# A change to a kernel

A Trainium2 kernel in Tile for eight cores. Each change is traced through the code before it is run; then its result is given, and at the end why.

## The inputs

From the reference program:

~~~python
D_MODEL = 2048
BATCH = 1
SEQ = 256
DEPTH = 1
F32 = jnp.float32
CHUNK = 64
N_META = 16
N_MIXERS = 3
CONV_WIDTH = 31
MLA_HEADS = D_MODEL // 128
MLA_Q_LORA = D_MODEL // 4
MLA_KV_LORA = D_MODEL // 8
MLA_NOPE = 128
MLA_ROPE = 64
MLA_V = 128
ROPE_THETA = 10000.0
Q_BLOCK = 128
HGRN_HEAD_DIM = 128
HGRN_HEADS = D_MODEL // HGRN_HEAD_DIM
HGRN_BLOCK = 16
N_EXPERTS = 32
N_GROUPS = 4
EXPERTS_PER_GROUP = N_EXPERTS // N_GROUPS
TOP_K = 2
EXPERT_FF = D_MODEL // 4
MOE_BLOCK = 256
DEEPNORM_ALPHA = (2 * DEPTH) ** 0.25
DEEPNORM_BETA = (8 * DEPTH) ** -0.25
N_CONV_LAYERS = len(range(0, DEPTH, N_MIXERS))
N_MLA_LAYERS = len(range(1, DEPTH, N_MIXERS))
N_HGRN_LAYERS = len(range(2, DEPTH, N_MIXERS))
LN_EPS = 1e-5
RMS_EPS = 1e-6
kernel_name = 'hybrid_chunk_causal_conv_mla_hgrn2_moe'
~~~

The reference program's inputs, by name, type and shape, before any split over the cores:

~~~text
x: bfloat16 [1, 256, 2048]
meta_tokens: bfloat16 [16, 2048]
ln_mix_g: bfloat16 [1, 2048]
ln_mix_b: bfloat16 [1, 2048]
ln_ffn_g: bfloat16 [1, 2048]
ln_ffn_b: bfloat16 [1, 2048]
conv_pw1_w: bfloat16 [1, 2048, 4096]
conv_pw1_b: bfloat16 [1, 4096]
conv_dw_w: bfloat16 [1, 31, 2048]
conv_dw_b: bfloat16 [1, 2048]
conv_ln_g: bfloat16 [1, 2048]
conv_ln_b: bfloat16 [1, 2048]
conv_pw2_w: bfloat16 [1, 2048, 2048]
conv_pw2_b: bfloat16 [1, 2048]
mla_wdq: bfloat16 [0, 2048, 512]
mla_q_norm_g: bfloat16 [0, 512]
mla_wuq: bfloat16 [0, 512, 3072]
mla_wdkv: bfloat16 [0, 2048, 320]
mla_kv_norm_g: bfloat16 [0, 256]
mla_wukv: bfloat16 [0, 256, 4096]
mla_wo: bfloat16 [0, 2048, 2048]
hgrn_w_in: bfloat16 [0, 2048, 8192]
hgrn_lb_logits: bfloat16 [1, 2048]
hgrn_norm_g: bfloat16 [0, 128]
hgrn_wo: bfloat16 [0, 2048, 2048]
router_w: bfloat16 [2048, 32]
router_b: bfloat16 [32]
moe_w_gate: bfloat16 [1, 32, 2048, 512]
moe_w_up: bfloat16 [1, 32, 2048, 512]
moe_w_down: bfloat16 [1, 32, 512, 2048]
~~~

## The kernel

This version passes the check below.

~~~python
import contextlib
from concourse import bass, mybir
from concourse.replica_groups import PhysicalAddress, get_dma_mask_from_physical, logical_to_physical_core_id
BF = mybir.dt.bfloat16
F32 = mybir.dt.float32
AF = mybir.ActivationFunctionType
ALU = mybir.AluOpType
AX = mybir.AxisListType
CORES = ("core_a", "core_b", "hbm")
D = 2048
T = 256
L = 272
NM = 16
KT = 16
W = 31
FF = 512
C = 64
ALPHA = 2.0 ** 0.25
LN_EPS = 1e-5
NA = 31
NB = 28
HOLD = 82
class Bump:
    def __init__(self, pool):
        self.pool, self.at = pool, 0
    def tile(self, shape, dtype, name):
        n = 2 if dtype == BF else 4
        for x in shape[1:]:
            n *= x
        t = self.pool.tile(shape, dtype, name=name, offset=self.at)
        self.at += -(-n // 32) * 32
        return t
def input_shard_spec():
    return {
        "conv_dw_w": (None, None, CORES),
        "conv_dw_b": (None, CORES),
        "conv_ln_g": (None, CORES),
        "conv_ln_b": (None, CORES),
        "conv_pw2_w": (None, None, CORES),
        "conv_pw2_b": (None, CORES),
        "moe_w_gate": (None, CORES, None, None),
        "moe_w_up": (None, CORES, None, None),
        "moe_w_down": (None, CORES, None, None),
    }
def kernel(tc, ins, outs):
    nc = tc.nc
    V, S, G, PE, SP = nc.vector, nc.scalar, nc.gpsimd, nc.tensor, nc.sync
    out = outs[0]
    with (
        tc.sbuf_pool(name="keep", bufs=1) as keep,
        tc.sbuf_pool(name="wa", bufs=NA) as wa,
        tc.sbuf_pool(name="moe", bufs=2) as moe,
        tc.sbuf_pool(name="spare", bufs=4) as spare,
        tc.psum_pool(name="ps", bufs=8) as psum,
        contextlib.ExitStack() as outer,
    ):
        def ps(name, shape=(128, 512), dt=F32):
            return psum.tile(list(shape), dt, tag="ps", name=name)
        every0 = keep.tile([128, 8, 4], F32, name="every0")
        ex1 = keep.tile([128, 4096], BF, name="ex1")
        ex2 = keep.tile([128, 4096], BF, name="ex2")
        every2 = keep.tile([128, 8, 2, 34], F32, name="every2")
        every1 = ex1[:].rearrange("p (r c t) -> p r c t", r=8, c=2)
        everyh = [ex2[:, t * 2048:(t + 1) * 2048].rearrange("p (r f) -> p r f", r=8) for t in range(2)]
        every3 = ex2[:].rearrange("p (h r f) -> p h r f", h=2, r=8)
        cst = keep.tile([128, 104], F32, name="cst")
        identb = keep.tile([128, 128], BF, name="identb")
        identf = keep.tile([128, 128], F32, name="identf")
        onesb = keep.tile([128, 128], BF, name="onesb")
        mhalf = keep.tile([128, 2], F32, name="mhalf")
        upper = keep.tile([128, 128], BF, name="upper")
        iota_s = keep.tile([128, C], F32, name="iota_s")
        iota8 = keep.tile([128, 8], F32, name="iota8")
        red = keep.tile([128, 2, 32], BF, name="red")
        own = keep.tile([128, 2, 32], BF, name="own")
        quad = keep.tile([128, 128], F32, name="quad")
        epsr = keep.tile([1, 130], F32, name="epsr")
        bsel = keep.tile([4, 128], BF, name="bsel")
        lnv = keep.tile([128, 4, 512], BF, name="lnv")
        gcon = keep.tile([128, 32], F32, name="gcon")
        bcon = keep.tile([128, 32], F32, name="bcon")
        rbias = keep.tile([128, 32], BF, name="rbias")
        msf = keep.tile([128, 2, 34], F32, name="msf")
        sgt = keep.tile([128, 2, 2, 128], BF, name="sgt")
        G.memset(identf[:], 0.0)
        G.affine_select(out=identf[:], in_=identf[:], compare_op=ALU.not_equal, fill=1.0, base=0,
                        pattern=[[-1, 128]], channel_multiplier=1)
        V.tensor_copy(identb[:], identf[:])
        V.memset(onesb[:], 1.0)
        wide = keep.tile([128, 512], BF, name="wide")
        V.memset(wide[:], 0.0)
        G.memset(mhalf[:], -0.5)
        with tc.collective(
            replica_groups=[list(range(8))],
            shared_outs=[every0[:], ex1[:], ex2[:], every2[:]],
            sems=12,
        ) as cc:
            def send(i, dst, src, acq=None, **kw):
                inc = cc.remote_dma_broadcast_einops(dst, src, remote_sem=cc.sems[i], **kw)
                cc.wait_inc(cc.sems[i], inc, acquire=[acq if acq is not None else dst])
            slot_no, hold = [0], []
            def chunks(srcs):
                i = slot_no[0] % (NA + NB)
                first = slot_no[0] < NA + NB
                slot_no[0] += 1
                wt = (wa if i < NA else wb).tile([128, 2, 512], BF, tag="w", name=f"w{slot_no[0]}")
                if first:
                    for h in range(2):
                        load = SP.dma_start(out=wt[:, h], in_=srcs[h * 128:(h + 1) * 128, :])
                        if 2 * i + h == HOLD:
                            tc.add_manual_dep(load.ins, hold[0].ins.name, mybir.DependencyInfo(
                                mybir.DependencyClass.Sync, mybir.DependencyReason.DATA), reason="lets the sends pass")
                elif srcs.shape[1] == 512:
                    SP.dma_start(out=wt[:], in_=srcs.rearrange("(h p) f -> p h f", p=128))
                else:
                    SP.dma_start(out=wt[:].rearrange("p h f -> p (h f)").rearrange("p (k f) -> p k f", f=256),
                                 in_=srcs.rearrange("(k p) f -> p k f", p=128))
                return wt
            if True:
                cl = outer.enter_context(tc.sbuf_pool(name="cl", bufs=1))
                conv, late = Bump(cl), Bump(cl)
                early_cm = tc.sbuf_pool(name="early", bufs=1)
                early = early_cm.__enter__()
                xin = early.tile([128, 2, D], BF, name="xin")
                meta = early.tile([NM, D], BF, name="meta")
                w1 = early.tile([128, KT, 2, 256], BF, name="w1")
                w2 = conv.tile([128, KT, 256], BF, name="w2")
                sm = early.tile([68, 128], BF, name="sm")
                sm2 = early.tile([36, 128], BF, name="sm2")
                rw = conv.tile([128, KT, 32], BF, name="rw")
                gb2 = conv.tile([128, 2, KT], BF, name="gb2")
                rwo = conv.tile([128, 2, 32], BF, name="rwo")
                vec4 = conv.tile([4, 4, 512], BF, name="vec4")
                hres = conv.tile([128, 2, T], F32, name="hres")
                msh = conv.tile([128, 2, T], BF, name="msh")
                grw = conv.tile([128, 2, 32], F32, name="grw")
                xres = conv.tile([128, 2, T], BF, name="xres")
                b2 = conv.tile([128, T], BF, name="b2")
                for c in range(2):
                    S.dma_start(out=sm[c * 31:(c + 1) * 31, :], in_=ins["conv_dw_w"][0, :, c * 128:(c + 1) * 128])
                S.dma_start(out=xin[:, 0], in_=ins["x"][0, 0:128, :])
                S.dma_start(out=xin[:, 1], in_=ins["x"][0, 128:256, :])
                pid = SP.partition_id()
                for ag in range(2):
                    SP.dma_start(out=sm[62 + 2 * ag:64 + 2 * ag, :],
                                 in_=ins["conv_pw1_b"][0, bass.ds(pid * 256 + ag * D, 256)].rearrange("(c p) -> c p", p=128))
                SP.dma_start(out=sm[66:68, :], in_=ins["conv_dw_b"][0, :].rearrange("(c p) -> c p", p=128))
                SP.dma_start(out=meta[:], in_=ins["meta_tokens"][:, :])
                G.dma_start(out=sm2[0:2, :], in_=ins["conv_ln_g"][0, :].rearrange("(c p) -> c p", p=128))
                G.dma_start(out=sm2[2:4, :], in_=ins["conv_ln_b"][0, :].rearrange("(c p) -> c p", p=128))
                G.dma_start(out=sm2[4:20, :], in_=ins["ln_mix_g"][0, :].rearrange("(c p) -> c p", p=128))
                G.dma_start(out=sm2[20:36, :], in_=ins["ln_mix_b"][0, :].rearrange("(c p) -> c p", p=128))
                for kk in range(4):
                    for ag in range(2):
                        SP.dma_start(
                            out=w1[:, kk * 4:(kk + 1) * 4, ag, :],
                            in_=ins["conv_pw1_w"][0, kk * 512:(kk + 1) * 512, bass.ds(pid * 256 + ag * D, 256)].rearrange(
                                "(k p) f -> p k f", p=128),
                        )
                    if kk == 1:
                        SP.dma_start(out=b2[:], in_=ins["conv_pw2_b"][0, :].partition_broadcast(128))
                        SP.dma_start(out=rwo[:], in_=ins["router_w"][bass.ds(pid * 256, 256), :].rearrange(
                            "(c p) e -> p c e", p=128))
                for kk in range(4):
                    SP.dma_start(out=w2[:, kk * 4:(kk + 1) * 4],
                                 in_=ins["conv_pw2_w"][0, kk * 512:(kk + 1) * 512, :].rearrange("(k p) f -> p k f", p=128))
                    if kk < 2:
                        SP.dma_start(
                            out=xres[:, kk],
                            in_=ins["x"][0, :, bass.ds(pid * 256, 256)].rearrange("(s t p) f -> t s p f", t=2, p=16)[kk])
                    elif kk == 2:
                        SP.dma_start(out=rbias[:], in_=ins["router_b"][:].partition_broadcast(128))
                G.memset(upper[:], 0.0)
                G.affine_select(out=upper[:], in_=upper[:], compare_op=ALU.is_gt, fill=1.0, base=1,
                                pattern=[[-1, 128]], channel_multiplier=1)
                G.iota(iota_s[:], pattern=[[1, C]], base=0, channel_multiplier=0, allow_small_or_imprecise_dtypes=True)
                G.iota(iota8[:], pattern=[[1, 8]], base=0, channel_multiplier=0, allow_small_or_imprecise_dtypes=True)
                G.memset(bsel[:], 1.0)
                G.affine_select(out=bsel[:], in_=bsel[:], compare_op=ALU.is_ge, fill=0.0, base=0,
                                pattern=[[1, 128]], channel_multiplier=-32)
                G.affine_select(out=bsel[:], in_=bsel[:], compare_op=ALU.is_ge, fill=0.0, base=31,
                                pattern=[[-1, 128]], channel_multiplier=32)
                G.dma_start(out=rw[:], in_=ins["router_w"][:, :].rearrange("(p k) e -> p k e", k=KT))
                G.dma_start(out=gb2[:, 0], in_=ins["ln_mix_g"][0, :].rearrange("(p k) -> p k", k=KT))
                G.dma_start(out=gb2[:, 1], in_=ins["ln_mix_b"][0, :].rearrange("(p k) -> p k", k=KT))
                for i, n in enumerate(["ln_mix_g", "ln_mix_b", "ln_ffn_g", "ln_ffn_b"]):
                    G.dma_start(out=vec4[:, i, :], in_=ins[n][0, :].rearrange("(b f) -> b f", f=512))
                pwarm = ps("pwarm")
                sgd = early.tile([128, 1], F32, name="sgd")
                S.activation(sgd[:], mhalf[:, 0:1], AF.Sigmoid)
                for i in range(6):
                    PE.matmul(pwarm[:], lhsT=onesb[:], rhs=wide[:], start=True, stop=True)
                xT = early.tile([128, KT, L], BF, name="xT")
                for g0 in range(0, KT, 3):
                    n = min(3, KT - g0)
                    tp = ps(f"tp{g0}", (128, 3, L), BF)
                    for i in range(n):
                        k = g0 + i
                        cs = slice(k * 128, (k + 1) * 128)
                        PE.transpose(tp[:, i, 16:144], xin[:, 0, cs], identb[:])
                        PE.transpose(tp[:, i, 144:272], xin[:, 1, cs], identb[:])
                        PE.transpose(tp[:, i, 0:16], meta[:, cs], identb[0:16, 0:16])
                    if (g0 // 3) % 2 == 0:
                        V.tensor_copy(xT[:, g0:g0 + n, :], tp[:, 0:n, :])
                    else:
                        S.copy(xT[:, g0:g0 + n, :], tp[:, 0:n, :])
                    if g0 == 3:
                        tps = ps("tps", (128, 68), BF)
                        PE.transpose(tps[:], sm[:], identb[0:68, 0:68])
                        V.tensor_copy(cst[:, 0:68], tps[:])
                dg = early.tile([128, 2 * W, 128], BF, name="dg")
                for j in range(2 * W):
                    dj, sj = dg[:, j, :], cst[:, j:j + 1]
                    if j % 8 in (2, 6):
                        G.tensor_scalar(out=dj, in0=identb[:], scalar1=sj, scalar2=None, op0=ALU.mult)
                    elif j % 8 in (0, 4):
                        S.activation(dj, identb[:], AF.Copy, scale=sj)
                    else:
                        V.tensor_scalar(out=dj, in0=identb[:], scalar1=sj, scalar2=None, op0=ALU.mult)
                u = early.tile([128, 2, 14 + L], BF, name="u")
                G.memset(u[:, :, 0:14], 0.0)
                p1 = [[ps(f"p1_{ag}{c}", (128, L)) for c in range(2)] for ag in range(2)]
                lag = 5
                for kk in range(KT + lag):
                    for c, k in ((0, kk), (1, kk - lag)):
                        if 0 <= k < KT:
                            for ag in range(2):
                                PE.matmul(p1[ag][c][:], lhsT=w1[:, k, ag, c * 128:(c + 1) * 128], rhs=xT[:, k, :],
                                          start=(k == 0), stop=(k == KT - 1))
                sg = early.tile([128, 2, L], F32, name="sg")
                for c in range(2):
                    S.activation(sg[:, c], p1[1][c][:], AF.Sigmoid, bias=cst[:, 64 + c:65 + c])
                    V.scalar_tensor_tensor(out=u[:, c, 14:14 + L], in0=p1[0][c][:], scalar=cst[:, 62 + c:63 + c],
                                           in1=sg[:, c], op0=ALU.add, op1=ALU.mult)
                tps2 = ps("tps2", (128, 36), BF)
                PE.transpose(tps2[:], sm2[:], identb[0:36, 0:36])
                V.tensor_copy(cst[:, 68:104], tps2[:])
                v = conv.tile([128, 2, T], F32, name="v")
                vv = conv.tile([128, 2, 2, T], BF, name="vv")
                pst = ps("pst", (128, 2, 2))
                for c in range(2):
                    pc = ps(f"pc{c}", (128, T))
                    for j in range(W):
                        PE.matmul(pc[:], lhsT=dg[:, c * W + j, :], rhs=u[:, c, j:j + T], start=(j == 0), stop=(j == W - 1))
                    S.activation(vv[:, c, 1], pc[:], AF.Square, bias=cst[:, 66 + c:67 + c])
                    V.tensor_scalar(out=v[:, c], in0=pc[:], scalar1=cst[:, 66 + c:67 + c], scalar2=None, op0=ALU.add)
                    V.tensor_copy(vv[:, c, 0], v[:, c])
                    for q in (1, 0):
                        for t in range(2):
                            PE.matmul(pst[:, q, t:t + 1], lhsT=vv[:, c, q, t * 128:(t + 1) * 128], rhs=onesb[:, 0:1],
                                      start=(c == 0 and q == 1 and t == 0), stop=(c == 1), skip_group_check=True)
                early_cm.__exit__(None, None, None)
                wb = outer.enter_context(tc.sbuf_pool(name="wb", bufs=NB, reuse_waits="tile"))
                srow = conv.tile([128, 4], F32, name="srow")
                V.tensor_copy(srow[:], pst[:].rearrange("p q t -> p (q t)"))
                send(0, every0[:], srow[:], repeat="R p f -> S p R f")
                css = conv.tile([128, 4], F32, name="css")
                order = tc.manual_schedule(engines={mybir.EngineType.PE, mybir.EngineType.DVE})
                order.__enter__()
                V.tensor_reduce(out=css[:], in_=every0[:].rearrange("p r f -> p f r"), axis=AX.X, op=ALU.add)
                cs = conv.tile([128, 2, 2], F32, name="cs")
                cv = conv.tile([128, 2], F32, name="cv")
                V.tensor_scalar(out=cs[:, 0], in0=css[:, 0:2], scalar1=1.0 / D, scalar2=None, op0=ALU.mult)
                V.tensor_tensor(out=cv[:], in0=css[:, 0:2], in1=css[:, 0:2], op=ALU.mult)
                V.scalar_tensor_tensor(out=cv[:], in0=css[:, 2:4], scalar=float(D), in1=cv[:], op0=ALU.mult, op1=ALU.subtract)
                V.tensor_scalar(out=cv[:], in0=cv[:], scalar1=1.0 / D / D, scalar2=LN_EPS, op0=ALU.mult, op1=ALU.add)
                G.tensor_tensor(out=cs[:, 1], in0=cv[:], in1=mhalf[:], op=ALU.pow)
                pbb = ps("pbb", (128, 2, T))
                for q in range(2):
                    for t in range(2):
                        PE.matmul(pbb[:, q, t * 128:(t + 1) * 128], lhsT=cs[:, q, t:t + 1].to_broadcast([128, 128]),
                                  rhs=identf[:], start=(q == 0 and t == 0), stop=True, skip_group_check=True)
                dlt = conv.tile([128, 2, T], F32, name="dlt")
                for c in range(2):
                    V.tensor_tensor(out=dlt[:, c], in0=v[:, c], in1=pbb[:, 0], op=ALU.subtract)
                for c in range(2):
                    V.tensor_tensor(out=dlt[:, c], in0=dlt[:, c], in1=pbb[:, 1], op=ALU.mult)
                act = conv.tile([128, 2, T], BF, name="act")
                sg2 = conv.tile([128, 2, T], F32, name="sg2")
                for c in range(2):
                    gsc, bsc = cst[:, 68 + c:69 + c], cst[:, 70 + c:71 + c]
                    S.activation(sg2[:, c], dlt[:, c], AF.Sigmoid, bias=bsc, scale=gsc)
                    V.tensor_scalar(out=dlt[:, c], in0=dlt[:, c], scalar1=gsc, scalar2=bsc, op0=ALU.mult, op1=ALU.add)
                for c in range(2):
                    V.tensor_tensor(out=act[:, c].rearrange("q (t s p) -> q s t p", t=2, p=16),
                                    in0=dlt[:, c].rearrange("q (s t p) -> q s t p", t=2, p=16),
                                    in1=sg2[:, c].rearrange("q (s t p) -> q s t p", t=2, p=16), op=ALU.mult)
                order.__exit__(None, None, None)
                send(1, every1[:], act[:], repeat="R p c t -> S p R c t")
                for i in range(12):
                    PE.matmul(pwarm[:], lhsT=act[:, 0, 0:128], rhs=wide[:], start=True, stop=True)
                for t in range(2):
                    V.scalar_tensor_tensor(out=hres[:, t], in0=xres[:, t], scalar=ALPHA, in1=b2[:], op0=ALU.mult, op1=ALU.add)
                pidv = V.partition_id()
                gmix = cst[:, 72:88]
                gown = conv.tile([128, 2], F32, name="gown")
                V.tensor_copy(gown[:], cst[:, bass.ds(pidv * 2 + 72, 2)])
                for c in range(2):
                    V.tensor_scalar(out=grw[:, c], in0=rwo[:, c], scalar1=gown[:, c:c + 1], scalar2=None, op0=ALU.mult)
                pg = ps("pgcon", (128, 2, 32))
                for i in range(2):
                    for k in range(KT):
                        PE.matmul(pg[:, i], lhsT=gb2[:, i, k:k + 1].to_broadcast([128, 128]), rhs=rw[:, k, :],
                                  start=(k == 0), stop=(k == KT - 1))
                V.tensor_copy(gcon[:], pg[:, 0])
                V.tensor_copy(bcon[:], pg[:, 1])
                for c in range(2):
                    V.scalar_tensor_tensor(out=grw[:, c], in0=gcon[:], scalar=-1.0 / D, in1=grw[:, c], op0=ALU.mult, op1=ALU.add)
                V.memset(red[:], 0.0)
                V.memset(own[:], 0.0)
                red16 = conv.tile([128, 16], F32, name="red16")
                V.tensor_reduce(out=red16[:], in_=identf[:].rearrange("m (r p) -> m p r", p=16), axis=AX.X, op=ALU.add)
                for t in range(2):
                    V.tensor_copy(red[:, t, t * 16:(t + 1) * 16], red16[:])
                    V.tensor_copy(own[:, t, t * 16:(t + 1) * 16], identb[:, bass.ds(pidv * 16, 16)])
                q32 = conv.tile([128, 32], F32, name="q32")
                V.tensor_reduce(out=q32[:], in_=identf[:].rearrange("m (b j) -> m j b", j=32), axis=AX.X, op=ALU.add)
                V.tensor_scalar(out=quad[:].rearrange("m (b j) -> m b j", j=32),
                                in0=q32[:].unsqueeze(1).to_broadcast([128, 4, 32]), scalar1=0.25, scalar2=None, op0=ALU.mult)
                V.memset(epsr[:, 0:128], 1.0)
                V.memset(epsr[:, 128:129], 0.0)
                V.memset(epsr[:, 129:130], LN_EPS)
                for i in range(4):
                    pl = ps(f"plnv{i}")
                    PE.matmul(pl[:], lhsT=bsel[:], rhs=vec4[:, i, :], start=True, stop=True)
                    S.copy(lnv[:, i], pl[:])
                hp = conv.tile([128, 2, T], F32, name="hp")
                hsq = conv.tile([128, 2, T], F32, name="hsq")
                pms, phs = [], []
                for t in range(2):
                    pm = ps(f"pm{t}", (128, T))
                    for k in range(KT):
                        lh = every1[:, k // 2, k % 2, t * 128:(t + 1) * 128]
                        PE.matmul(pm[:], lhsT=lh, rhs=w2[:, k, :], start=(k == 0), stop=(k == KT - 1))
                    pms.append(pm)
                for t in range(2):
                    pm = pms[t]
                    V.scalar_tensor_tensor(out=hp[:, t], in0=pm[:], scalar=1.0, in1=hres[:, t], op0=ALU.mult, op1=ALU.add,
                                           accum_out=msf[:, t, 0:1])
                    S.activation(hsq[:, t], hp[:, t], AF.Square, accum_out=msf[:, t, 1:2])
                    V.tensor_copy(msh[:, t], hp[:, t])
                    send(2 + t, everyh[t][:], msh[:, t], repeat="R p f -> S p R f")
                    ph = ps(f"ph{t}", (128, 2, 128))
                    for c in range(2):
                        PE.transpose(ph[:, c], hp[:, t, c * 128:(c + 1) * 128], identf[:])
                    phs.append(ph)
                for t in range(2):
                    ph = phs[t]
                    hT = conv.tile([128, 2, 128], F32, name=f"hT{t}")
                    S.copy(hT[:], ph[:])
                    pl = ps(f"plog{t}", (128, 32))
                    for c in range(2):
                        PE.matmul(pl[:], lhsT=hT[:, c], rhs=grw[:, c], start=(c == 0), stop=(c == 1))
                    stat_copy = V.tensor_copy(msf[:, t, 2:34], pl[:])
                hold.append(stat_copy)
                send(4, every2[:], msf[:], repeat="R p t f -> S p R t f")
            if True:
                z = late.tile([128, 2, D], BF, name="z")
                xt = late.tile([128, KT, 4 * C], BF, name="xt")
                order = tc.manual_schedule(engines={mybir.EngineType.DVE})
                order.__enter__()
                sst = late.tile([128, 2, 2], F32, name="sst")
                raw = late.tile([128, 2, 32], F32, name="raw")
                V.tensor_reduce(out=sst[:], in_=every2[:, :, :, 0:2].rearrange("p r t f -> p t f r"), axis=AX.X, op=ALU.add)
                rstd = late.tile([128, 2], F32, name="rstd")
                tm = late.tile([128, 2], F32, name="tm")
                nmr = late.tile([128, 2], F32, name="nmr")
                V.tensor_tensor(out=tm[:], in0=sst[:, :, 0], in1=sst[:, :, 0], op=ALU.mult)
                V.scalar_tensor_tensor(out=tm[:], in0=sst[:, :, 1], scalar=float(D), in1=tm[:], op0=ALU.mult, op1=ALU.subtract)
                V.tensor_scalar(out=tm[:], in0=tm[:], scalar1=1.0 / D / D, scalar2=LN_EPS, op0=ALU.mult, op1=ALU.add)
                G.tensor_tensor(out=rstd[:], in0=tm[:], in1=mhalf[:], op=ALU.pow)
                wk = late.tile([128, 128], BF, name="wk")
                S.activation(wk[:], wide[:, 0:128], AF.Copy, scale=sst[:, 0, 0:1])
                V.tensor_reduce(out=raw[:], in_=every2[:, :, :, 2:34].rearrange("p r t f -> p t f r"), axis=AX.X, op=ALU.add)
                lg = late.tile([128, 2, 32], F32, name="lg")
                sc = late.tile([128, 2, 4, 8], F32, name="sc")
                sel = late.tile([128, 2, 4, 8], F32, name="sel")
                oh1 = late.tile([128, 2, 4, 8], F32, name="oh1")
                oh2 = late.tile([128, 2, 4, 8], F32, name="oh2")
                m8 = late.tile([128, 2, 4, 8], F32, name="m8")
                i8 = late.tile([128, 2, 4, 8], mybir.dt.uint32, name="i8")
                ovf = ex2[:].rearrange("p (t c) -> p t c", t=2)
                gs = late.tile([128, 2, 8], F32, name="gs")
                g8 = late.tile([128, 2, 8], F32, name="g8")
                gi = late.tile([128, 2, 8], mybir.dt.uint32, name="gi")
                goh = late.tile([128, 2, 4], F32, name="goh")
                gmx = late.tile([128, 2], F32, name="gmx")
                G.memset(gs[:], -1e30)
                for t in range(2):
                    V.scalar_tensor_tensor(out=lg[:, t], in0=raw[:, t], scalar=rstd[:, t:t + 1], in1=bcon[:], op0=ALU.mult,
                                           op1=ALU.add)
                V.scalar_tensor_tensor(out=nmr[:], in0=sst[:, :, 0], scalar=-1.0 / D, in1=rstd[:], op0=ALU.mult, op1=ALU.mult)
                S.activation(sc[:].rearrange("p t g e -> p t (g e)"), lg[:], AF.Sigmoid)
                V.tensor_tensor(out=sel[:].rearrange("p t g e -> p t (g e)"), in0=sc[:].rearrange("p t g e -> p t (g e)"),
                                in1=rbias[:].unsqueeze(1).to_broadcast([128, 2, 32]), op=ALU.add)
                for t in range(2):
                    S.activation(z[:, t], everyh[t][:].rearrange("p r f -> p (r f)"), AF.Identity, bias=nmr[:, t:t + 1],
                                 scale=rstd[:, t:t + 1])
                G.memset(ovf, 0.0)
                def b8(a):
                    return a.unsqueeze(3).to_broadcast([128, 2, 4, 8])
                for t in range(2):
                    for g in range(4):
                        V.max(out=m8[:, t, g], in_=sel[:, t, g])
                V.tensor_tensor(out=gs[:, :, 0:4], in0=m8[:, :, :, 0], in1=m8[:, :, :, 1], op=ALU.add)
                for t in range(2):
                    for g in range(4):
                        V.max_index(out=i8[:, t, g], in_max=m8[:, t, g], in_values=sel[:, t, g])
                    V.max(out=g8[:, t], in_=gs[:, t])
                for t in range(2):
                    V.max_index(out=gi[:, t], in_max=g8[:, t], in_values=gs[:, t])
                order.__exit__(None, None, None)
                iota8b = iota8[:].unsqueeze(1).unsqueeze(1).to_broadcast([128, 2, 4, 8])
                V.tensor_tensor(out=oh1[:], in0=iota8b, in1=b8(i8[:, :, :, 0]), op=ALU.is_equal)
                V.tensor_tensor(out=oh2[:], in0=iota8b, in1=b8(i8[:, :, :, 1]), op=ALU.is_equal)
                V.tensor_tensor(out=goh[:], in0=iota8[:, 0:4].unsqueeze(1).to_broadcast([128, 2, 4]),
                                in1=gi[:, :, 0:1].to_broadcast([128, 2, 4]), op=ALU.is_equal)
                V.tensor_tensor(out=oh1[:], in0=oh1[:], in1=oh2[:], op=ALU.add)
                V.tensor_tensor(out=oh1[:], in0=oh1[:], in1=b8(goh[:]), op=ALU.mult)
                V.tensor_tensor(out=sc[:], in0=sc[:], in1=oh1[:], op=ALU.mult)
                V.tensor_reduce(out=gmx[:], in_=sc[:].rearrange("p t g e -> p t (g e)"), axis=AX.X, op=ALU.add)
                V.reciprocal(gmx[:], gmx[:])
                ml = late.tile([128, 2, 4], BF, name="ml")
                gl = late.tile([128, 2, 4], F32, name="gl")
                V.tensor_copy(ml[:], oh1[:].rearrange("p t g e -> p t (g e)")[:, :, bass.ds(pidv * 4, 4)])
                V.tensor_tensor(out=gl[:], in0=sc[:].rearrange("p t g e -> p t (g e)")[:, :, bass.ds(pidv * 4, 4)],
                                in1=gmx[:].unsqueeze(2).to_broadcast([128, 2, 4]), op=ALU.mult)
                pp = ps("ppos", (128, 2, 4))
                PE.matmul(pp[:], lhsT=upper[:], rhs=ml[:], start=True, stop=False, skip_group_check=True)
                PE.matmul(pp[:, 1], lhsT=onesb[:], rhs=ml[:, 0], start=False, stop=True, skip_group_check=True)
                pcnt = ps("pcnt", (1, 4))
                cnt = late.tile([1, 8], mybir.dt.int32, name="cnt")
                for t in range(2):
                    PE.matmul(pcnt[:], lhsT=onesb[:, 0:1], rhs=ml[:, t], start=(t == 0), stop=(t == 1))
                pos = late.tile([128, 2, 4], F32, name="pos")
                V.tensor_scalar(out=pos[:], in0=ml[:], scalar1=-1000.0, scalar2=1000.0, op0=ALU.mult, op1=ALU.add)
                V.tensor_tensor(out=pos[:], in0=pos[:], in1=pp[:], op=ALU.add)
                selm = late.tile([128, 2, 4, C], BF, name="selm")
                sgm = late.tile([128, 2, 4, C], BF, name="sgm")
                for t in range(2):
                    V.tensor_tensor(out=selm[:, t], in0=iota_s[:].unsqueeze(1).to_broadcast([128, 4, C]),
                                    in1=pos[:, t].unsqueeze(2).to_broadcast([128, 4, C]), op=ALU.is_equal)
                with tc.manual_schedule(engines={mybir.EngineType.PE, mybir.EngineType.SP}):
                    def gather(k):
                        px = ps(f"px{k}", (128, 4 * C))
                        for t in range(2):
                            PE.matmul(px[:], lhsT=z[:, t, k * 128:(k + 1) * 128], rhs=selm[:, t], start=(t == 0), stop=(t == 1))
                        if k % 2 == 0:
                            V.tensor_scalar(out=xt[:, k], in0=px[:], scalar1=cst[:, 72 + k:73 + k], scalar2=cst[:, 88 + k:89 + k],
                                            op0=ALU.mult, op1=ALU.add)
                        else:
                            S.activation(xt[:, k], px[:], AF.Identity, bias=cst[:, 88 + k:89 + k], scale=cst[:, 72 + k:73 + k])
                    base = late.tile([128, 512], F32, name="base")
                    bh = late.tile([128, 512], BF, name="bh")
                    bl = late.tile([128, 512], BF, name="bl")
                    def own_rows():
                        pz = ps("pz")
                        for b in range(4):
                            for t in range(2):
                                PE.matmul(pz[b * 32:(b + 1) * 32, :], lhsT=own[:, t, :], rhs=z[:, t, b * 512:(b + 1) * 512],
                                          start=(t == 0), stop=(t == 1), tile_position=(0, 32 * b))
                        V.tensor_tensor(out=base[:], in0=pz[:], in1=lnv[:, 0], op=ALU.mult)
                        V.tensor_tensor(out=base[:], in0=base[:], in1=lnv[:, 1], op=ALU.add)
                        V.tensor_scalar(out=base[:], in0=base[:], scalar1=ALPHA, scalar2=None, op0=ALU.mult)
                        S.copy(bh[:], base[:])
                        V.tensor_tensor(out=bl[:], in0=base[:], in1=bh[:], op=ALU.subtract)
                    def one_more(e):
                        pd = [ps(f"pd{j}", (128, 2, T)) for j in range(4)]
                        for j in range(4):
                            PE.matmul(pd[j][:].rearrange("p g t -> p (g t)"), lhsT=wide[:, 0:128], rhs=wide[:],
                                      start=True, stop=False, skip_group_check=True)
                        with tc.For_i(0, KT, 2) as k0:
                            for k in range(2):
                                xk = moe.tile([128, T], BF, tag="xk", name="xk")
                                V.tensor_copy(xk[:], xtf[:, bass.ds((k0 + k) * T, T)])
                                for gu, nm in enumerate(("moe_w_gate", "moe_w_up")):
                                    wt = spare.tile([128, 512], BF, tag="v", name=f"v{gu}")
                                    G.dma_start(out=wt[:], in_=ins[nm][0].rearrange("e d f -> (e d) f")[
                                        bass.ds(e * D + (k0 + k) * 128, 128), :])
                                    for j in range(4):
                                        PE.matmul(pd[j][:, gu], lhsT=wt[:, j * 128:(j + 1) * 128], rhs=xk[:],
                                                  start=False, stop=False, skip_group_check=True)
                        for j in range(4):
                            sgd = moe.tile([128, T], F32, tag="sgx", name="sgd")
                            S.activation(sgd[:], pd[j][:, 0], AF.Sigmoid)
                            V.tensor_tensor(out=sgd[:], in0=sgd[:], in1=pd[j][:, 0], op=ALU.mult)
                            V.tensor_tensor(out=hto[:, j], in0=sgd[:], in1=pd[j][:, 1], op=ALU.mult)
                        for t in range(2):
                            V.tensor_copy(gk[:, t:t + 1], go[:, t, bass.ds(e, 1)])
                        with tc.For_i(0, 4, 1) as b:
                            pd2 = [ps(f"po{t}") for t in range(2)]
                            for j in range(4):
                                wt = spare.tile([128, 512], BF, tag="v", name=f"u{j}")
                                G.dma_start(out=wt[:], in_=ins["moe_w_down"][0].rearrange("e f d -> (e f) d")[
                                    bass.ds(e * FF + j * 128, 128), bass.ds(b * 512, 512)])
                                for t in range(2):
                                    PE.matmul(pd2[t][:], lhsT=hto[:, j, t * 128:(t + 1) * 128], rhs=wt[:],
                                              start=(j == 0), stop=(j == 3))
                            for t in range(2):
                                oc = ovf[:, t, bass.ds(b * 512, 512)]
                                V.scalar_tensor_tensor(out=oc, in0=pd2[t][:], scalar=gk[:, t:t + 1], in1=oc,
                                                       op0=ALU.mult, op1=ALU.add)
                    go = late.tile([128, 2, 4], F32, name="go")
                    hto = late.tile([128, 4, T], BF, name="hto")
                    gk = late.tile([128, 2], F32, name="gk")
                    xtf = xt[:].rearrange("p k c -> p (k c)")
                    def overflow():
                        most = nc.values_load(cnt[:, 4:5], min_val=0, max_val=T,
                                              skip_runtime_bounds_check_because="a count of the 256 tokens")
                        with tc.If(most > C):
                            V.tensor_scalar(out=go[:], in0=pos[:], scalar1=float(C), scalar2=None, op0=ALU.is_ge)
                            V.tensor_scalar(out=pos[:], in0=pos[:], scalar1=float(T), scalar2=None, op0=ALU.is_le)
                            V.tensor_tensor(out=go[:], in0=go[:], in1=pos[:], op=ALU.mult)
                            V.tensor_tensor(out=go[:], in0=go[:], in1=gl[:], op=ALU.mult)
                            gmix2, bmix2 = cst[:, 72:88], cst[:, 88:104]
                            with tc.For_i(0, KT, 2) as k0:
                                for k in range(2):
                                    pa = ps("pa", (128, 2, 128), BF)
                                    for t in range(2):
                                        PE.transpose(pa[:, t], z[:, t, bass.ds((k0 + k) * 128, 128)], identb[:])
                                    V.tensor_copy(gk[:, 0:1], gmix2[:, bass.ds(k0 + k, 1)])
                                    V.tensor_copy(gk[:, 1:2], bmix2[:, bass.ds(k0 + k, 1)])
                                    V.tensor_scalar(out=xtf[:, bass.ds((k0 + k) * T, T)], in0=pa[:].rearrange("p t q -> p (t q)"),
                                                    scalar1=gk[:, 0:1], scalar2=gk[:, 1:2], op0=ALU.mult, op1=ALU.add)
                            with tc.For_i(0, 4, 1) as e:
                                V.tensor_copy(cnt[:, 6:7], cnt[:, bass.ds(e, 1)])
                                here = nc.values_load(cnt[:, 6:7], min_val=0, max_val=T,
                                                      skip_runtime_bounds_check_because="a count of the 256 tokens")
                                with tc.If(here > C):
                                    one_more(e)
                    def gate_slots():
                        pt = ps("psgt", (128, 2, 2, 128), BF)
                        for t in range(2):
                            V.tensor_tensor(out=sgm[:, t], in0=selm[:, t], in1=gl[:, t].unsqueeze(2).to_broadcast([128, 4, C]),
                                            op=ALU.mult)
                            for pr in range(2):
                                PE.transpose(pt[:, pr, t], sgm[:, t, 2 * pr:2 * pr + 2, :].rearrange("p e s -> p (e s)"), identb[:])
                        V.tensor_copy(sgt[:], pt[:])
                    hts = []
                    ahead = 3
                    for i in range(13):
                        PE.matmul(pwarm[:], lhsT=wk[:], rhs=wide[:], start=True, stop=True)
                    for e in range(4):
                        pe = ps(f"pe{e}", (128, 2, 4, C))
                        for k in range(-ahead if e == 0 else 0, KT):
                            if e == 0 and k + ahead < KT:
                                gather(k + ahead)
                            if k < 0:
                                continue
                            if k % 2 == 0:
                                wts = [chunks(ins[nm][0, e, k * 128:(k + 2) * 128, :]) for nm in ("moe_w_gate", "moe_w_up")]
                            for gu in range(2):
                                for j in range(4):
                                    PE.matmul(pe[:, gu, j], lhsT=wts[gu][:, k % 2, j * 128:(j + 1) * 128],
                                              rhs=xt[:, k, e * C:(e + 1) * C],
                                              start=(k == 0 and gu == 0 and j == 0), stop=(k == KT - 1), skip_group_check=True)
                        sgx = moe.tile([128, 4, C], F32, tag="sgx", name="sgx")
                        ht = late.tile([128, 4, C], BF, name=f"ht{e}")
                        S.activation(sgx[:], pe[:, 0], AF.Sigmoid)
                        V.tensor_tensor(out=sgx[:], in0=sgx[:], in1=pe[:, 0], op=ALU.mult)
                        V.tensor_tensor(out=ht[:], in0=sgx[:], in1=pe[:, 1], op=ALU.mult)
                        hts.append(ht)
                        if e == 0:
                            own_rows()
                        if e == 0:
                            V.tensor_copy(cnt[:, 0:4], pcnt[:])
                            V.tensor_reduce(out=cnt[:, 4:5], in_=cnt[:, 0:4], axis=AX.X, op=ALU.max)
                        if e == 1:
                            gate_slots()
                    overflow()
                    fin = ps("fin")
                    PE.matmul(fin[:], lhsT=identb[:], rhs=bh[:], start=True, stop=False, skip_group_check=True)
                    PE.matmul(fin[:], lhsT=identb[:], rhs=bl[:], start=False, stop=False, skip_group_check=True)
                    pf = ps("pf", (128, 2))
                    PE.matmul(pf[:], lhsT=epsr[:, 0:128], rhs=epsr[:, 128:130], start=True, stop=False, skip_group_check=True)
                    f = base
                    fbn = late.tile([128, 2, 6], F32, name="fbn")
                    fst = late.tile([128, 2], F32, name="fst")
                    def stats(h):
                        V.bn_stats(out=fbn[:, h], in_=fin[:, h * 256:(h + 1) * 256])
                        if h == 1:
                            V.bn_aggr(out=fst[:], in_=fbn[:].rearrange("p h s -> p (h s)"))
                            V.scalar_tensor_tensor(out=fst[:, 1:2], in0=fst[:, 0:1], scalar=fst[:, 0:1], in1=fst[:, 1:2],
                                                   op0=ALU.mult, op1=ALU.add)
                            PE.matmul(pf[:], lhsT=quad[:], rhs=fst[:], start=False, stop=True, skip_group_check=True)
                    blocks = ((0, 512), (512, 512), (1024, 512), (1536, 256), (1792, 256))
                    py, ys, pqs = {}, {}, {}
                    def down(i, pr):
                        c0, n = blocks[i]
                        m = 1024 // n
                        p = py[i, pr] = ps(f"py{i}{pr}", (128, n))
                        for k in range(0, 4, m):
                            for h in range(2):
                                e = 2 * pr + h
                                wt = chunks(ins["moe_w_down"][0, e, k * 128:(k + m) * 128, c0:c0 + n])
                                wt = wt[:].rearrange("p h f -> p (h f)")
                                for kk in range(m):
                                    PE.matmul(p[h * C:(h + 1) * C, :], lhsT=hts[e][:, k + kk, :],
                                              rhs=wt[:, kk * n:(kk + 1) * n], start=(k + kk == 0), stop=(k + kk == 3),
                                              tile_position=(0, h * C), skip_group_check=True)
                        y = ys[i, pr] = moe.tile([128, 512], BF, name=f"y{pr}")
                        S.copy(y[:, 0:n], p[:])
                    def combine(i, pr):
                        c0, n = blocks[i]
                        if pr == 0:
                            pqs[i] = [ps(f"pq{i}{t}", (128, n)) for t in range(2)]
                        last = i >= 3
                        for t in range(2):
                            if pr == 0 and last:
                                PE.matmul(pqs[i][t][:], lhsT=identb[:], rhs=ovf[:, t, c0:c0 + n], start=True, stop=False)
                            PE.matmul(pqs[i][t][:], lhsT=sgt[:, pr, t, :], rhs=ys[i, pr][:, 0:n],
                                      start=(pr == 0 and not last), stop=(pr == 1))
                        if pr == 1:
                            yp = late.tile([128, 2, n], BF, name=f"yp{i}")
                            if last:
                                S.copy(yp[:, 0], pqs[i][0][:])
                                V.tensor_copy(yp[:, 1], pqs[i][1][:])
                            else:
                                for t in range(2):
                                    V.tensor_tensor(out=yp[:, t], in0=pqs[i][t][:], in1=ovf[:, t, c0:c0 + n], op=ALU.add)
                            rcb = ex1[:, c0 * 2:(c0 + n) * 2].rearrange("p (t f) -> p t f", t=2)
                            send(5 + i, rcb, yp[:], rearrange="R (S p) t f -> S (R p) t f")
                    def reduce(i):
                        c0, n = blocks[i]
                        b, o0 = c0 // 512, c0 % 512
                        rcb = ex1[:, c0 * 2:(c0 + n) * 2].rearrange("p (t f) -> p t f", t=2)
                        for t in range(2):
                            PE.matmul(fin[b * 32:(b + 1) * 32, o0:o0 + n], lhsT=red[:, t, :], rhs=rcb[:, t, :], start=False,
                                      stop=(t == 1), tile_position=(0, 32 * b), skip_group_check=True)
                        if i >= 3:
                            stats(i - 3)
                    down(0, 0)
                    down(0, 1)
                    for i in range(5):
                        combine(i, 0)
                        if i < 4:
                            down(i + 1, 0)
                        if i == 3:
                            reduce(0)
                        combine(i, 1)
                        if i < 4:
                            if i == 3:
                                reduce(1)
                            down(i + 1, 1)
                        if i == 3:
                            reduce(2)
                    reduce(3)
                    reduce(4)
                fm = late.tile([128, 2], F32, name="fm")
                nv = late.tile([128, 1], F32, name="nv")
                fr = late.tile([128, 1], F32, name="fr")
                V.tensor_copy(fm[:], pf[:])
                V.scalar_tensor_tensor(out=nv[:], in0=fm[:, 0:1], scalar=fm[:, 0:1], in1=fm[:, 1:2], op0=ALU.mult,
                                       op1=ALU.subtract, reverse1=True)
                G.tensor_tensor(out=fr[:], in0=nv[:], in1=mhalf[:, 0:1], op=ALU.pow)
                V.scalar_tensor_tensor(out=f[:], in0=fin[:], scalar=fm[:, 0:1], in1=lnv[:, 2], op0=ALU.subtract, op1=ALU.mult)
                os = []
                for h in range(2):
                    cs = slice(h * 256, (h + 1) * 256)
                    o = late.tile([128, 256], BF, name=f"o{h}")
                    V.scalar_tensor_tensor(out=o[:], in0=f[:, cs], scalar=fr[:, 0:1], in1=lnv[:, 3, cs], op0=ALU.mult,
                                           op1=ALU.add)
                    os.append(o)
                for arm in tc.SwitchCoreId([mybir.EngineType.Pool]):
                    rank = arm.logical % 8
                    def phys(r):
                        return logical_to_physical_core_id(arm.logical - rank + r, arm.node_id_4)
                    to = PhysicalAddress.from_phys(phys(0))
                    for h in range(2):
                        cc.remote_dma(every3[:, h, rank, :], os[h][:], remote_sem=cc.sems[10 + h], pid=to.pnc,
                                      routing_id=to.rid, dma_engine_mask=get_dma_mask_from_physical(phys(rank), phys(0)))
                    if rank == 0:
                        total = sum(get_dma_mask_from_physical(phys(r), phys(0)).bit_count() for r in range(8))
                        for h in range(2):
                            cc.wait_inc(cc.sems[10 + h], total, acquire=[every3[:, h]])
                for h in range(2):
                    for b in range(4):
                        eng = SP if b % 2 == 0 else S
                        eng.dma_start(
                            out=out[0].rearrange("(s j) (b h f) -> h b j s f", j=32, h=2, f=256)[h, b],
                            in_=every3[b * 32:(b + 1) * 32, h],
                        )
~~~

## The check

Each version is built for the chip and then run in the instruction-level simulator with its race detector on. The run must end, and the outputs must be finite and agree with the reference within bounds. A version can fail by a data race, a semaphore race, a deadlock, NaN or inf, wrong values, a read of memory that it has not written, or a refusal by the build. The simulator fills memory that was never written with NaN and refuses most reads of bytes that still belong to an earlier tile. Tile gives a tile its slot at its first write; tiles of one tag take their slots in the order in which the code first writes them, while other ready work may be reordered; a deadlock over slots is found when the kernel is built.

## Change 1, to the kernel above

~~~diff
--- before.py
+++ after.py
@@ -464,8 +464,7 @@
                         V.tensor_scalar(out=base[:], in0=base[:], scalar1=ALPHA, scalar2=None, op0=ALU.mult)
                         S.copy(bh[:], base[:])
                         V.tensor_tensor(out=bl[:], in0=base[:], in1=bh[:], op=ALU.subtract)
-                    def one_more(e):
-                        pd = [ps(f"pd{j}", (128, 2, T)) for j in range(4)]
+                    def one_more(e, pd):
                         for j in range(4):
                             PE.matmul(pd[j][:].rearrange("p g t -> p (g t)"), lhsT=wide[:, 0:128], rhs=wide[:],
                                       start=True, stop=False, skip_group_check=True)
@@ -488,17 +487,17 @@
                         for t in range(2):
                             V.tensor_copy(gk[:, t:t + 1], go[:, t, bass.ds(e, 1)])
                         with tc.For_i(0, 4, 1) as b:
-                            pd2 = [ps(f"po{t}") for t in range(2)]
+                            pd2 = [pd[t][:].rearrange("p g t -> p (g t)") for t in range(2)]
                             for j in range(4):
                                 wt = spare.tile([128, 512], BF, tag="v", name=f"u{j}")
                                 G.dma_start(out=wt[:], in_=ins["moe_w_down"][0].rearrange("e f d -> (e f) d")[
                                     bass.ds(e * FF + j * 128, 128), bass.ds(b * 512, 512)])
                                 for t in range(2):
-                                    PE.matmul(pd2[t][:], lhsT=hto[:, j, t * 128:(t + 1) * 128], rhs=wt[:],
+                                    PE.matmul(pd2[t], lhsT=hto[:, j, t * 128:(t + 1) * 128], rhs=wt[:],
                                               start=(j == 0), stop=(j == 3))
                             for t in range(2):
                                 oc = ovf[:, t, bass.ds(b * 512, 512)]
-                                V.scalar_tensor_tensor(out=oc, in0=pd2[t][:], scalar=gk[:, t:t + 1], in1=oc,
+                                V.scalar_tensor_tensor(out=oc, in0=pd2[t], scalar=gk[:, t:t + 1], in1=oc,
                                                        op0=ALU.mult, op1=ALU.add)
                     go = late.tile([128, 2, 4], F32, name="go")
                     hto = late.tile([128, 4, T], BF, name="hto")
@@ -513,21 +512,22 @@
                             V.tensor_tensor(out=go[:], in0=go[:], in1=pos[:], op=ALU.mult)
                             V.tensor_tensor(out=go[:], in0=go[:], in1=gl[:], op=ALU.mult)
                             gmix2, bmix2 = cst[:, 72:88], cst[:, 88:104]
+                            pd = [ps(f"pd{j}", (128, 2, T)) for j in range(4)]
                             with tc.For_i(0, KT, 2) as k0:
                                 for k in range(2):
-                                    pa = ps("pa", (128, 2, 128), BF)
+                                    pa = pd[k][:, 0].rearrange("p (t q) -> p t q", t=2)
                                     for t in range(2):
-                                        PE.transpose(pa[:, t], z[:, t, bass.ds((k0 + k) * 128, 128)], identb[:])
+                                        PE.matmul(pa[:, t], lhsT=z[:, t, bass.ds((k0 + k) * 128, 128)], rhs=identb[:], start=True, stop=True)
                                     V.tensor_copy(gk[:, 0:1], gmix2[:, bass.ds(k0 + k, 1)])
                                     V.tensor_copy(gk[:, 1:2], bmix2[:, bass.ds(k0 + k, 1)])
-                                    V.tensor_scalar(out=xtf[:, bass.ds((k0 + k) * T, T)], in0=pa[:].rearrange("p t q -> p (t q)"),
+                                    V.tensor_scalar(out=xtf[:, bass.ds((k0 + k) * T, T)], in0=pd[k][:, 0],
                                                     scalar1=gk[:, 0:1], scalar2=gk[:, 1:2], op0=ALU.mult, op1=ALU.add)
                             with tc.For_i(0, 4, 1) as e:
                                 V.tensor_copy(cnt[:, 6:7], cnt[:, bass.ds(e, 1)])
                                 here = nc.values_load(cnt[:, 6:7], min_val=0, max_val=T,
                                                       skip_runtime_bounds_check_because="a count of the 256 tokens")
                                 with tc.If(here > C):
-                                    one_more(e)
+                                    one_more(e, pd)
                     def gate_slots():
                         pt = ps("psgt", (128, 2, 2, 128), BF)
                         for t in range(2):
@@ -567,7 +567,6 @@
                             V.tensor_reduce(out=cnt[:, 4:5], in_=cnt[:, 0:4], axis=AX.X, op=ALU.max)
                         if e == 1:
                             gate_slots()
-                    overflow()
                     fin = ps("fin")
                     PE.matmul(fin[:], lhsT=identb[:], rhs=bh[:], start=True, stop=False, skip_group_check=True)
                     PE.matmul(fin[:], lhsT=identb[:], rhs=bl[:], start=False, stop=False, skip_group_check=True)
@@ -630,22 +629,22 @@
                         if i >= 3:
                             stats(i - 3)
                     down(0, 0)
+                    overflow()
                     down(0, 1)
-                    for i in range(5):
-                        combine(i, 0)
-                        if i < 4:
-                            down(i + 1, 0)
-                        if i == 3:
-                            reduce(0)
-                        combine(i, 1)
-                        if i < 4:
-                            if i == 3:
-                                reduce(1)
-                            down(i + 1, 1)
-                        if i == 3:
-                            reduce(2)
-                    reduce(3)
-                    reduce(4)
+                    for i in range(1, 4):
+                        down(i, 0)
+                        down(i, 1)
+                        combine(i - 1, 0)
+                        combine(i - 1, 1)
+                    down(4, 0)
+                    combine(3, 0)
+                    combine(3, 1)
+                    combine(4, 0)
+                    down(4, 1)
+                    reduce(0)
+                    combine(4, 1)
+                    for i in range(1, 5):
+                        reduce(i)
                 fm = late.tile([128, 2], F32, name="fm")
                 nv = late.tile([128, 1], F32, name="nv")
                 fr = late.tile([128, 1], F32, name="fr")
~~~

### Trace

1. The hunks, in order.
 - `one_more(e, pd)`: takes four PSUM tiles instead of making them.
 - `pd2`: becomes [128, 512] views of `pd[0]` and `pd[1]`; the tiles `po0`, `po1` go.
 - `overflow`: `pd` (4 banks, tag "ps") is made inside the outer `If`. `pa` becomes a view of `pd[k][:, 0]`, and `PE.transpose` into BF becomes `PE.matmul` into F32.
 - The call `overflow()` moves from before `fin` to between `down(0, 0)` and `down(0, 1)`.
 - The tail loop is rewritten: a new interleave of `down`, `combine` and `reduce`. It touches tag "ps", tags y0/y1, the weight slots, sems 5 to 9 and ex1.

2. `pa` as a matmul. `lhsT=z[:, t, ds(.., 128)]` is [128, 128] bf16 and `rhs=identb[:]` is [128, 128] bf16, so the product is the transpose of z. The output `pd[k][:, 0]` is 256 fp32 columns, 1 KiB of a 2 KiB bank, and `pa[:, t]` is 128 of them. fp32 is the output type that a matmul writes, and products with 1.0 are exact. The second matmul (t=1) has `start=True` in the same bank. The Trainium skill's PSUM page states that this clears bits, not data, and the t=0 half accumulates nothing more, so its values stay. `V.tensor_scalar` reads [128, 256] fp32 from PSUM as its only tensor and writes 256 = T columns of `xtf`. The operands are legal and the values match the old ones.

3. Is `pd` overwritten too early? For k0 = 0, 2, ..., 14, k=0 uses `pd[0]` and k=1 uses `pd[1]`. The next trip's matmul must follow the previous V read of the same tile, which the loop edge orders. In `one_more`, each `pd[j]` begins with a 512-column zero matmul with `start=True`, which overwrites all the transposed leftovers. That closes the reuse.

4. `pd2` over `pd[0]` and `pd[1]`. Their gate/up sums are read by `S.activation(sgd[:], pd[j][:, 0]...)` and the two V multiplies into `hto`. The down matmul reads `hto[:, j]`, and its first write to `pd[0]` must follow those reads, since Tile tracks them on one tile. `start=(j == 0)` restarts the bank on every b trip, b=0 to 3, and the V read of trip b precedes the write of trip b+1. The next expert's zero matmul restarts again.

5. Does a group left open trouble the new start? The gate/up matmuls have `stop=False` throughout but carry `skip_group_check=True`; the down matmul does not carry it and starts on the same bank. On the chip `last_mm` has no effect and `first_mm` resets the bits. How the group check treats a group that was skipped is not printed; opting out suggests that it is not counted as pending. With a mean of 16 tokens per expert (256*2/32) against C = 64, this branch is probably not taken at run time. A small doubt remains.

6. Slot assignment inside control flow. `pd[0]`, `pd[1]` are first written in the k0 loop, and `pd[2]`, `pd[3]` inside the inner `If`, while all four tiles are made outside. Is that form accepted? The passing code does the like with `gk` (made outside, first written in the k0 loop, used again in the e loop) and `hto` (first written in the inner `If`), though those have fixed offsets. The old `pa` and `po` took "ps" slots inside loops. Both halves of the form are thus present, but not together in one tile; a residual risk.

7. Banks at the new call site. Live: `fin`, `pf` and at most `py00` if its `S.copy` is late: 3. `pwarm` ended with its 13 matmuls; `px`, `pz`, `psgt` and `pe0..3` have had their readers issued. Adding 4 for `pd` gives 7 of 8. The removed `pa`, `po0`, `po1` would have needed more, so the merge is what lets the moved call fit. `fin` and `pf` hold open sums across the branch, but in banks that no other tile shares.

8. Data moved across the call. `overflow` writes `ovf`, `xt`, `go`, `pos`, `hto`, `gk`, `cnt`. `down` reads `hts` and weights only; `ovf` is first read in `combine(0, ..)`, still after the branch. `xt` was last read by e=3's matmuls. `cnt[:, 4:5]` is written at e=0. SP now meets the branch after 64 + 4 chunks; the branch's condition needs only `cnt`, and SP does not wait on a later load.

9. Weight slots. Order of `down`: (0,0), (0,1), (1,0), (1,1), (2,0), (2,1), (3,0), (3,1), (4,0), (4,1), the same as before. Chunk 60 takes slot 0, last used by expert 0, and the cycle of 59 stays in step with PE order.

10. y tiles, bufs=2 per tag. y0: down(0,0), down(1,0), then down(2,0) needs the first back. `combine(0, 0)` runs before it, in trip i=1. In the middle, down(3,0) needs (1,0), consumed in trip i=2. Last, down(4,0) needs (2,0), consumed in trip i=3. y1: down(4,1) needs (2,1), also consumed. Even if all y shared one tag of two, only the ACT copy would wait, while PE goes on to the releasing combine.

11. PSUM through the tail. Trip i=1: `fin`, `pf`, `py10`, `py11`, `pq00`, `pq01` = 6. The end: `fin`, `pf`, `pq3` x2, `pq4` x2, `py41` = 7, more if an earlier tile's reader is late, and each old tile's reader (S or V copy) needs nothing later on PE. No cycle over slots arises.

12. Sends. Sems 5 to 9 are still used in order i=0..4, each on its own ex1 range. PE first blocks at `reduce(0)`, after `combine(4, 0)` and `down(4, 1)`; it needs every core's send 5, which each core issues before its own `reduce(0)`. `combine(4, 1)` sits behind `reduce(0)` only, so no core waits on a send 9 held behind it. `every3` overlies `ovf` on core 0: a remote core's final write follows its `reduce(4)` and all earlier ones, which need core 0's five sends, each made after that block's `ovf` read.

13. `reduce` runs 0, 1, 2, 3, 4. `fin` was opened with `start=True` over all 512 columns, so all blocks accumulate; `stats(0)` after reduce(3), `stats(1)` after reduce(4), as needed. Every block is combined before it is reduced.

14. Weighing. The riskiest new access is the shared `pd`, above all its first write within nested control flow and the unskipped start after open groups; the zero matmul with `start=True` closes its values. The tail order closes on slots, sends and values. No fault follows from the printed lines, so a pass is expected, with a build refusal as the chief remaining risk.

Verdict before the run: it passes the check (chance of passing: 80 in 100).

### Result

The version passed the check.

## Why change 1 passed

A near version deadlocked:

~~~text
concourse.bass_interp.DeadlockException: Deadlock detected!
Tile pa_1664 (needed by I-1647, BassTileConditionalBlock from kernel.py::510) is waiting for a slot of tag 'ps' of pool 'ps' (bufs=8); only 2 of that tag's slots are held (by fin_1614, pf_1617), but this control-flow block can't start until as many are free as its body uses.
If the tiles on a line above must be live at the same time, raise bufs= for their tag or give some of them another tag.
Core 0, ins I-1797, InstDMACopy from kernel.py::114 deadlocked waiting for instruction I-1647, BassTileConditionalBlock from kernel.py::510 to start in instruction I-1797
[cut]
~~~

From that version to this one:

~~~diff
--- before.py
+++ after.py
@@ -465,6 +465,5 @@
                         S.copy(bh[:], base[:])
                         V.tensor_tensor(out=bl[:], in0=base[:], in1=bh[:], op=ALU.subtract)
-                    def one_more(e):
-                        pd = [ps(f"pd{j}", (128, 2, T)) for j in range(4)]
+                    def one_more(e, pd):
                         for j in range(4):
                             PE.matmul(pd[j][:].rearrange("p g t -> p (g t)"), lhsT=wide[:, 0:128], rhs=wide[:],
@@ -489,5 +488,5 @@
                             V.tensor_copy(gk[:, t:t + 1], go[:, t, bass.ds(e, 1)])
                         with tc.For_i(0, 4, 1) as b:
-                            pd2 = [ps(f"po{t}") for t in range(2)]
+                            pd2 = [pd[t][:].rearrange("p g t -> p (g t)") for t in range(2)]
                             for j in range(4):
                                 wt = spare.tile([128, 512], BF, tag="v", name=f"u{j}")
@@ -495,9 +494,9 @@
                                     bass.ds(e * FF + j * 128, 128), bass.ds(b * 512, 512)])
                                 for t in range(2):
-                                    PE.matmul(pd2[t][:], lhsT=hto[:, j, t * 128:(t + 1) * 128], rhs=wt[:],
+                                    PE.matmul(pd2[t], lhsT=hto[:, j, t * 128:(t + 1) * 128], rhs=wt[:],
                                               start=(j == 0), stop=(j == 3))
                             for t in range(2):
                                 oc = ovf[:, t, bass.ds(b * 512, 512)]
-                                V.scalar_tensor_tensor(out=oc, in0=pd2[t][:], scalar=gk[:, t:t + 1], in1=oc,
+                                V.scalar_tensor_tensor(out=oc, in0=pd2[t], scalar=gk[:, t:t + 1], in1=oc,
                                                        op0=ALU.mult, op1=ALU.add)
                     go = late.tile([128, 2, 4], F32, name="go")
@@ -514,12 +513,13 @@
                             V.tensor_tensor(out=go[:], in0=go[:], in1=gl[:], op=ALU.mult)
                             gmix2, bmix2 = cst[:, 72:88], cst[:, 88:104]
+                            pd = [ps(f"pd{j}", (128, 2, T)) for j in range(4)]
                             with tc.For_i(0, KT, 2) as k0:
                                 for k in range(2):
-                                    pa = ps("pa", (128, 2, 128), BF)
+                                    pa = pd[k][:, 0].rearrange("p (t q) -> p t q", t=2)
                                     for t in range(2):
-                                        PE.transpose(pa[:, t], z[:, t, bass.ds((k0 + k) * 128, 128)], identb[:])
+                                        PE.matmul(pa[:, t], lhsT=z[:, t, bass.ds((k0 + k) * 128, 128)], rhs=identb[:], start=True, stop=True)
                                     V.tensor_copy(gk[:, 0:1], gmix2[:, bass.ds(k0 + k, 1)])
                                     V.tensor_copy(gk[:, 1:2], bmix2[:, bass.ds(k0 + k, 1)])
-                                    V.tensor_scalar(out=xtf[:, bass.ds((k0 + k) * T, T)], in0=pa[:].rearrange("p t q -> p (t q)"),
+                                    V.tensor_scalar(out=xtf[:, bass.ds((k0 + k) * T, T)], in0=pd[k][:, 0],
                                                     scalar1=gk[:, 0:1], scalar2=gk[:, 1:2], op0=ALU.mult, op1=ALU.add)
                             with tc.For_i(0, 4, 1) as e:
@@ -528,5 +528,5 @@
                                                       skip_runtime_bounds_check_because="a count of the 256 tokens")
                                 with tc.If(here > C):
-                                    one_more(e)
+                                    one_more(e, pd)
                     def gate_slots():
                         pt = ps("psgt", (128, 2, 2, 128), BF)
~~~

The riskiest place is the move of `overflow()` to a point after `fin` and `pf` are first written. Both stay live past `reduce(4)`, since `fin` and `pf` are read after it, so at most 6 of the 8 "ps" banks can be free there.

The deciding rule comes from the message: a control-flow block "can't start until as many are free as its body uses". The near version's body has seven tile names: `pa` (made twice, by `for k in range(2)`), `pd0` to `pd3`, `po0`, `po1`. Its message shows only `fin_1614` and `pf_1617` holding slots, and the block I-1647 still waiting for `pa_1664`. So the free 6 were too few; the exact count the builder demanded is not printed. I-1797, likely a weight load in `chunks`, then waited for I-1647 to start.

Here `pd = [ps(f"pd{j}", (128, 2, T)) for j in range(4)]` is the body's only "ps" allocation. `pa = pd[k][:, 0].rearrange(...)` and `pd2 = [pd[t][:]...]` are views of it, so 2 + 4 = 6, or 7 if `py00` is still held.

In the passing kernel `overflow()` stood before `fin`, with neither tile live. The shared banks keep their values: tracked reads precede each rewrite, and `start=True` restarts each bank. Whether the check's inputs take the branch is not printed.

On a chip. No chip run of this version is shown, and a pass in the simulator leaves that open.

The trace in hindsight. The forecast was right. Step 7 decided it: `fin`, `pf` and at most `py00` make 3, four `pd` tiles make 7 of 8, and "the merge is what lets the moved call fit". Recounted, the seven old names would have made at least 9 even without `py00`. The step counted live tiles; the message adds that the whole block waits for its body's slots before starting.

Step 6's doubt, whether `pd` may be made in the outer `If` and first written in nested control flow, is settled for the build. Step 5's "probably not taken" is a guess that the result does not settle. Steps 3 and 4, the values inside the branch, may therefore be not run.

To carry over. When a conditional block that takes PSUM tiles is moved into the lifetime of long-held tiles, add those held tiles to the number of slots the block's whole body uses and compare the sum with `bufs`.
